# A change to a kernel

A Trainium2 kernel in raw Bass. Each change is traced through the code before it is run; then its result is given, and at the end why.

## The inputs

From the reference program:

~~~python
D_MODEL = 1024
BATCH = 1
SEQ = 512
DEPTH = 1
DEC_BATCH = 1
DEC_SEQ = 32
PAST_LEN = 1024
CHUNK = 64
Q_BLOCK = 128
EPS = 1e-6
ROPE_THETA = 10000.0
A_WIDTH = D_MODEL // 2
A_HD = 64
A_HEADS = A_WIDTH // A_HD
A_KV = 2
IDX_HEADS = 4
IDX_DIM = 64
INDEX_TOPK = 256
B_WIDTH = D_MODEL - A_WIDTH
B_HEADS = 4
B_DV = B_WIDTH // B_HEADS
B_DK = B_DV // 2
GATE_RANK = 16
GATE_TAU = 16.0
N_EXPERTS = 32
TOP_K = 4
D_FF = D_MODEL
SWIGLU_LIMIT = 7.0
SWIGLU_ALPHA = 1.702
MOE_BLOCK = 128
IN_WIDTHS = (A_HEADS * A_HD, A_KV * A_HD, A_KV * A_HD, IDX_HEADS * IDX_DIM, IDX_DIM, IDX_HEADS,
             B_HEADS * B_DK, B_HEADS * B_DK, B_HEADS * B_DV, GATE_RANK, B_WIDTH)
D_IN = sum(IN_WIDTHS)
kernel_name = 'hybrid_dsa_gla_moe_stream_step'
_drawn_inputs = setup_inputs
def setup_inputs(seed: int = 0) -> dict:
    key = jax.random.key(seed)
    ks = jax.random.split(key, 32)
    def nrm(k, shape, scale):
        return jax.random.normal(k, shape, jnp.float32) * scale
    d_mix = A_WIDTH + B_WIDTH
    return {
        'x_prompt': nrm(ks[0], (BATCH, SEQ, D_MODEL), 1.0),
        'x_sample': nrm(ks[1], (DEC_BATCH, DEC_SEQ, D_MODEL), 1.0),
        'cache_k': nrm(ks[2], (DEPTH, DEC_BATCH, PAST_LEN, A_KV, A_HD), 1.0),
        'cache_v': nrm(ks[3], (DEPTH, DEC_BATCH, PAST_LEN, A_KV, A_HD), 1.0),
        'cache_kidx': nrm(ks[4], (DEPTH, DEC_BATCH, PAST_LEN, IDX_DIM), 1.0),
        'state_gla': nrm(ks[5], (DEPTH, DEC_BATCH, B_HEADS, B_DK, B_DV), 0.3),
        'c_prompt': nrm(ks[6], (BATCH, D_MODEL), 1.0),
        'c_sample': nrm(ks[7], (DEC_BATCH, D_MODEL), 1.0),
        'w_mod': nrm(ks[8], (DEPTH, D_MODEL, 6 * D_MODEL), 0.5 * D_MODEL ** -0.5),
        'b_mod': nrm(ks[9], (DEPTH, 6 * D_MODEL), 0.02),
        'g_mix': 1.0 + nrm(ks[10], (DEPTH, D_MODEL), 0.02),
        'g_ffn': 1.0 + nrm(ks[11], (DEPTH, D_MODEL), 0.02),
        'w_in': nrm(ks[12], (DEPTH, D_MODEL, D_IN), D_MODEL ** -0.5),
        'gla_w_gate': nrm(ks[13], (DEPTH, GATE_RANK, B_HEADS * B_DK), GATE_RANK ** -0.5),
        'gla_b_gate': nrm(ks[14], (DEPTH, B_HEADS * B_DK), 0.1),
        'gla_g_out': 1.0 + nrm(ks[15], (DEPTH, B_DV), 0.02),
        'w_out': nrm(ks[16], (DEPTH, d_mix, D_MODEL), d_mix ** -0.5),
        'w_router': nrm(ks[17], (DEPTH, D_MODEL, N_EXPERTS), D_MODEL ** -0.5),
        'b_router': nrm(ks[18], (DEPTH, N_EXPERTS), 0.01),
        'w_gate_up': nrm(ks[19], (DEPTH, N_EXPERTS, D_MODEL, 2 * D_FF), D_MODEL ** -0.5),
        'b_gate_up': nrm(ks[20], (DEPTH, N_EXPERTS, 2 * D_FF), 0.01),
        'w_down': nrm(ks[21], (DEPTH, N_EXPERTS, D_FF, D_MODEL), D_FF ** -0.5),
        'b_down': nrm(ks[22], (DEPTH, N_EXPERTS, D_MODEL), 0.01),
        'w_mod_final': nrm(ks[23], (D_MODEL, 2 * D_MODEL), 0.5 * D_MODEL ** -0.5),
        'b_mod_final': nrm(ks[24], (2 * D_MODEL,), 0.02),
        'g_final': 1.0 + nrm(ks[25], (D_MODEL,), 0.02),
    }
def setup_inputs(seed=0):
    import zlib
    import numpy as np
    out = dict(_drawn_inputs(seed))
    spreads = {}
    factors = {'state_gla': 3.443,
     'g_ffn': 3.746,
     'gla_g_out': 8.0,
     'b_router': 6.035,
     'b_gate_up': 8.0,
     'b_down': 64.0,
     'g_final': 8.437,
     'b_mod_final': 2.897}
    for name, (base, spread) in spreads.items():
        noise = np.random.default_rng([zlib.crc32(name.encode()), seed]).standard_normal(out[name].shape)
        drawn = base * np.exp(spread * noise) if base else spread * noise
        out[name] = __import__('jax').numpy.asarray(drawn.astype(out[name].dtype))
    for name, factor in factors.items():
        out[name] = (out[name] * factor).astype(out[name].dtype)
    return out
~~~

## The kernel

This version passes the check below. Parts that the changes do not touch are left out, as marked.

~~~python
from contextlib import ExitStack
import concourse.bass as bass
from concourse import mybir
F32 = mybir.dt.float32
I32 = mybir.dt.int32
U32 = mybir.dt.uint32
ALU = mybir.AluOpType
ACT = mybir.ActivationFunctionType
AX = mybir.AxisListType
P = 128
D = 1024
KD = D // P
SEQ, DEC, PAST = 512, 32, 1024
NTOK = SEQ + DEC
T = 5
ROWS = [P, P, P, P, DEC]
TOK = [0, 128, 256, 384, 512]
SAMPLE = 4
HD = 64
NH, NIH, NBH, DV = 8, 4, 4, 128
NKEYS = [128, 256, 384, 512, PAST + DEC]
TOPK_PROMPT, TOPK_SAMPLE = min(256, SEQ // 4), min(256, (PAST + DEC) // 4)
CHUNK = 64
NE, TOPE = 32, 4
GT = 32
WIDE, NARROW, LARGEST = 22, 9, 22
GROUPS = [3] * WIDE + [4] + [2] * NARROW
FIRST = [sum(GROUPS[:b]) for b in range(NE + 1)]
GMAX = max(GROUPS)
NB = FIRST[NE]
NOV = 57
NG = NB + NOV
TABW = NG + GMAX
NO_ROW = (1 << 20) - 1
BLOCKS = NTOK // GT
AHEAD = 2
EPS = 1e-6
NEG = -3.0e38
MASKED = -1.0e30
CW = 512
SLOT = KD * CW
FRONT_RING = 3
GUC, DNC = 4, 2
QUARTERS, QW = 4, D // 4
LIMIT, ALPHA = 7.0, 1.702
QA, KA, VA, QI, KI, WI, QG, KG, VG, LR, RG = 0, 512, 640, 768, 1024, 1088, 1092, 1348, 1604, 2116, 2132
ORDER = [SAMPLE, 0, 1, 2, 3]
PAIRS = NH // 2
UNITS = [(SAMPLE, 0), (SAMPLE, 1)] + [(t, h) for t in range(4) for h in range(PAIRS)]
LAST = [PAIRS - 1] * 4 + [1]
NORM_VAR = ("pv", 2, 1)
NORM_USE = [("pv", 2, 2), ("pv", 2, 3), ("pv", 3, 0), ("pv", 3, 1), ("pv", 3, 2)]
UNIT = {x: u for u, x in enumerate(UNITS)}
SEG = NKEYS[SAMPLE] // 4
EARLY_MODS, MODS = 4, 16
def front_chunks():
    c = [("mod", n) for n in range(EARLY_MODS)]
    c += [(x, 0) for x in ("qi", "kv", "qa", "qkg", "vg", "rg")]
    c += [("mod", n) for n in range(EARLY_MODS, MODS)]
    return c + [("out", 0), ("out", 1)]
def top_k_plan():
    plan = {}
    def after(step, *atoms):
        plan.setdefault(step, []).extend(atoms)
# ... lines 65 to 125 left out
STEPS = steps()
TOP_K = top_k_plan()
JOB = {s: j for j, s in enumerate(STEPS)}
NJOBS = len(STEPS)
class Carver:
    def __init__(self, ap, words):
        self.ap, self.at, self.words = ap, 0, words
    def take(self, words):
        assert self.at + words <= self.words, (self.at, words, self.words)
        self.at += words
        return self.ap[:, self.at - words:self.at]
def build(nc, a, outs):
# ... lines 138 to 140 left out
    with ctx:
        def sem(name):
            return ctx.enter_context(nc.semaphore(name))
        def dram(name, shape, dt=F32):
            return nc.dram_tensor(name, shape, dt, kind="Internal").ap()
# ... lines 146 to 150 left out
        RAW, KEEP, WORK = 3 * SLOT, 1340, 27176
        keep_t = ctx.enter_context(nc.sbuf_tensor("keep", [P, KEEP], F32))
        AREA = RAW + FRONT_RING * SLOT + WORK
        with ExitStack() as front:
            raw_ring = front.enter_context(nc.sbuf_tensor("raw_ring", [P, RAW], F32))
            ring = front.enter_context(nc.sbuf_tensor("front_ring", [P, FRONT_RING * SLOT], F32))
            work_t = front.enter_context(nc.sbuf_tensor("work", [P, WORK], F32))
        with ExitStack() as experts:
            EX_WORDS, EX_TABLES = 9344, 9048
            assert (2 * GUC + DNC) * SLOT + EX_WORDS <= AREA
            gu0_t = experts.enter_context(nc.sbuf_tensor("gu_even", [P, GUC * SLOT], F32))
            dn_t = experts.enter_context(nc.sbuf_tensor("down_w", [P, DNC * SLOT], F32))
            gu1_t = experts.enter_context(nc.sbuf_tensor("gu_odd", [P, GUC * SLOT], F32))
            ex_t = experts.enter_context(nc.sbuf_tensor("expert_work", [P, EX_WORDS], F32))
        EARLY_AT = (GUC + DNC) * SLOT
        FIN_WORDS = EARLY_AT + GUC * SLOT
        with nc.sbuf_tensor("final_work", [P, FIN_WORDS], F32) as fin_t:
            pass
        psum = ctx.enter_context(nc.psum_tensor("psum", [P, 8, 512], F32))
        def wslot(n):
            return ring[:, n * SLOT:(n + 1) * SLOT].rearrange("p (k n) -> p k n", k=KD)
        def gu_slot(par, c):
            return (gu0_t, gu1_t)[par][:, c * SLOT:(c + 1) * SLOT].rearrange("p (k n) -> p k n", k=2)
        def dn_slot(c):
            return dn_t[:, c * SLOT:(c + 1) * SLOT].rearrange("p (k n) -> p k n", k=4)
        keep = Carver(keep_t, KEEP)
        ident = keep.take(P)
        before = keep.take(P)
# ... lines 179 to 192 left out
        by_place = keep.take(NE).bitcast(I32)
# ... lines 194 to 229 left out
        STAGE = 9280
# ... lines 231 to 291 left out
        first_of, limit_of, place_of, tie = op.take(NE), op.take(NE), op.take(NE), op.take(NE)
# ... lines 293 to 332 left out
        loaded = [sem(f"loaded{n}") for n in range(FRONT_RING)]
        gu_in = [[sem(f"gu_in{par}{c}") for c in range(GUC)] for par in range(2)]
        dn_in = [sem(f"dn_in{c}") for c in range(DNC)]
        gu_ready, gu_done = sem("gu_ready"), sem("gu_done")
        dn_ready, dn_done = sem("dn_ready"), sem("dn_done")
        consts = sem("consts")
        c_in, x_in, cache_in, tabs_in = sem("c_in"), sem("x_in"), sem("cache_in"), sem("tabs_in")
# ... lines 340 to 369 left out
        gathered, xgT_ready = sem("gathered"), sem("xgT_ready")
# ... lines 371 to 382 left out
        FIN_DMAS = 7 + T
# ... lines 384 to 387 left out
        def note(eng, s):
            eng.sem_inc(s, 1)
        ROWS_S_DMAS, ROW_DMAS, ROUTER_DMAS, ROW_MODS = 4, 4, 2, 10
        BIAS_DMAS = 2
        class Order:
            def __init__(self, eng, s):
                self.eng, self.s, self.n = eng, s, 0
            def __call__(self, ins):
                self.n = self.n + 1
                ins.then_inc(self.s, 1)
                self.eng.wait_ge(self.s, self.n)
        def bank(j, b=0):
            return psum[:, 2 * (j % 4) + b, :]
        def group(j):
            return psum[:, 2 * (j % 4):2 * (j % 4) + 2, :].rearrange("p b n -> p (b n)")
        def down_sum(g_):
            return psum[:, GMAX + g_, 0:QW]
        SPAN = {"qi": 81, "kv": 64, "qa": P, "vg": P, "rg": P, "y": P}
        def halves(ap):
            return ap.rearrange("p (b n) -> p b n", b=2)
        def turned(j):
            return psum[:, 2 * (j % 4):2 * (j % 4) + 2, 0:NTOK // 2]
        def filled(eng, j):
            eng.wait_ge(psum_filled, j + 1)
        def in_sbuf(eng, step):
            j = JOB[step]
            eng.wait_ge(psum_drained[j % 4], j // 4 + 1)
        def free_group(eng, j):
            if j >= 4:
                eng.wait_ge(psum_drained[j % 4], j // 4)
        chunks = front_chunks()
        CH = {c: n for n, c in enumerate(chunks)}
        NCH = len(chunks)
# ... lines 421 to 435 left out
        def chunk_in(eng, c):
            eng.wait_ge(loaded[CH[c] % FRONT_RING], need[CH[c]])
# ... lines 438 to 444 left out
        def x_rows(t):
            return x_s if t == SAMPLE else x_p[TOK[t]:TOK[t] + P, :]
# ... lines 447 to 461 left out
        def _(sp):
            sp.dma_start(bias64[0:48, :], a["b_mod"][0].rearrange("(m n) -> m n", n=P)).then_inc(bias_rows_in, 16)
            sp.dma_start(bias64[48:64, :], a["b_mod_final"].rearrange("(m n) -> m n", n=P)).then_inc(bias_rows_in, 16)
            for n, c in enumerate(chunks):
# ... lines 466 to 469 left out
                for at_, w, src in chunk_cols(c):
                    sp.dma_start(wslot(s)[:, :, at_:at_ + w], src).then_inc(loaded[s], 16)
                if c == ("mod", 3):
                    sp.dma_start(ckidx, a["cache_kidx"][0, 0].rearrange("(t p) n -> p t n", p=P)).then_inc(kidx_in, 16)
# ... lines 474 to 481 left out
            def load_gu(par, c, e):
                src = w_gu[bass.ds(e, 1), :, 2 * c:2 * c + 2, :].rearrange("e p k n -> p (e k) n")
                sp.dma_start(gu_slot(par, c), src).then_inc(gu_in[par][c], 16)
            def load_dn(c, e):
                src = w_dn[bass.ds(e, 1), :, 4 * c:4 * c + 4, :].rearrange("e p k n -> p (e k) n")
                sp.dma_start(dn_slot(c), src).then_inc(dn_in[c], 16)
            def bias_rows(e):
                at_ = slice(0, P, GT)
                sp.dma_start(brow[at_, 0:2 * QW].rearrange("u (t n) -> u t n", t=2),
                             a["b_gate_up"][0][bass.ds(e, 1), :].rearrange("e (t u n) -> (e u) t n", t=2, u=QUARTERS)).then_inc(bias_in, 16)
                sp.dma_start(brow[at_, 2 * QW:3 * QW],
                             a["b_down"][0][bass.ds(e, 1), :].rearrange("e (u n) -> (e u) n", u=QUARTERS)).then_inc(bias_in, 16)
            def next_bias(b, e):
                sp.wait_ge(bias_ready, b + 1)
                bias_rows(e)
            def next_gu(b, par, e):
                for c in range(GUC):
                    sp.wait_ge(gu_done, b * GUC + c + 1)
                    load_gu(par, c, e)
            def next_dn(b, e):
                for c in range(DNC):
                    sp.wait_ge(dn_done, b * DNC + c + 1)
                    load_dn(c, e)
            for t in range(T):
# ... lines 506 to 539 left out
            bias_rows(0)
            in_sbuf(sp, ("over",))
            def at_place(b):
                return sp.value_load(by_place[0:1, bass.ds(b, 1)], min_val=0, max_val=NE - 1)
            with sp.Fori(0, NE // 2 - 1) as p_:
                for par in range(2):
                    e = at_place(p_ * 2 + par + 1)
                    next_bias(p_ * 2 + par, e)
                    next_gu(p_ * 2 + par, par, at_place(p_ * 2 + par + 2))
                    next_dn(p_ * 2 + par, e)
            e = at_place(NE - 1)
            next_bias(NE - 2, e)
            next_dn(NE - 2, e)
            n_over = sp.value_load(over[0:1, NOV:NOV + 1], min_val=0, max_val=NOV)
            first = sp.value_load(over[0:1, 0:1], min_val=0, max_val=NE - 1)
            next_bias(NE - 1, first)
            with sp.If(n_over > 0):
                next_gu(NE - 2, 0, first)
                next_dn(NE - 1, first)
                next_bias(NE, sp.value_load(over[0:1, 1:2], min_val=0, max_val=NE - 1))
                with sp.If(n_over > 1):
# ... lines 561 to 571 left out
            for t in range(T):
                R = ROWS[t]
# ... lines 574 to 581 left out
        def _(act_e):
            order = Order(act_e, act_s)
            sc = nc.scalar
            def leave(dst, j, t, lo_, n, fn=ACT.Copy):
                if t != SAMPLE:
                    return sc.activation(dst, bank(j)[0:ROWS[t], lo_:lo_ + n], fn)
                w = SPAN[STEPS[j][0]]
                for q in range(4):
                    x, y = max(lo_, q * w), min(lo_ + n, (q + 1) * w)
                    if x < y:
                        ins = sc.activation(dst[:, x - lo_:y - lo_], bank(j)[32 * q:32 * q + DEC, x - q * w:y - q * w], fn)
                return ins
# ... lines 594 to 608 left out
            for j, s in enumerate(STEPS):
# ... lines 610 to 612 left out
                R = ROWS[t] if t < T else 0
# ... lines 614 to 780 left out
                if s == NORM_VAR:
                    act_e.wait_ge(o_var, 1)
                    sc.activation(rr4, vv4, ACT.Sqrt).then_inc(o_sqrt, 1)
            def gate_sigmoid(n):
                act_e.wait_ge(gate_added, n + 1)
                sc.activation(es, gu_s[:, 0:QW], ACT.Sigmoid, scale=ALPHA).then_inc(gate_sig, 1)
            act_e.wait_ge(routed, 1)
            order(sc.activation(table_pull, ones[:, 0:1], ACT.Sigmoid))
            act_e.wait_ge(gates_made, 1)
            for i, t in enumerate(ORDER):
                act_e.dma_start(gates_dram[TOK[t]:TOK[t] + ROWS[t], :],
                                gates[0:ROWS[t], TOPE * i:TOPE * (i + 1)]).then_inc(gates_stored, 16)
            with act_e.Fori(0, WIDE) as b:
                for g_ in range(3):
                    gate_sigmoid(b * 3 + g_)
            for g_ in range(4):
                gate_sigmoid(FIRST[LARGEST] + g_)
            with act_e.Fori(0, NARROW) as b:
                for g_ in range(2):
                    gate_sigmoid(b * 2 + (FIRST[LARGEST + 1] + g_))
            act_e.wait_ge(gu_done, NE * GUC)
            act_e.wait_ge(gates_stored, 16 * T)
            act_e.dma_start(gate_rows[0:BLOCKS, :], gates_dram.rearrange("(b t) k -> b (t k)", t=GT)).then_inc(gate_rows_in, 16)
# ... lines 804 to 811 left out
            with act_e.If(n_over > 0):
                with act_e.Fori(0, n_over) as j:
                    gate_sigmoid(j + NB)
            act_e.wait_ge(ys_stored[1], 16 * sum(GROUPS[1::2]))
            act_e.wait_ge(ys_stored[0], n_over * 16 + 16 * sum(GROUPS[0::2]))
            act_e.wait_ge(gathered, (n_over + (NB + AHEAD)) * 16)
            act_e.wait_ge(bias_in, (n_over + NE + 1) * (BIAS_DMAS * 16))
            act_e.wait_ge(bias_ready, n_over + NE + 1)
            act_e.wait_ge(dn_done, (n_over + NE) * DNC)
            note(act_e, experts_done)
            for t in range(T):
# ... lines 823 to 828 left out
        def _(dve):
            order = Order(dve, dve_s)
            v = nc.vector
            def inv_sqrt(out, root, var, n, rows, spare=r2):
                o, r, x = out[0:rows, n], root[0:rows, n], var[0:rows, n]
                order(v.reciprocal(o, r))
                tmp = spare[0:rows, 0:o.shape[1]]
                order(v.tensor_tensor(tmp, o, o, ALU.mult))
                order(v.tensor_tensor(tmp, tmp, x, ALU.mult))
                order(v.tensor_scalar(tmp, tmp, -0.5, 1.5, ALU.mult, ALU.add))
                order(v.tensor_tensor(o, o, tmp, ALU.mult))
# ... lines 840 to 843 left out
            def x_scaled():
                dve.wait_ge(x_sq, 1)
                v.tensor_scalar(vv[:, 0:T], ss[:, 0:T], 1.0 / D, EPS, ALU.mult, ALU.add).then_inc(x_var, 1)
                dve.wait_ge(x_sqrt, 1)
                inv_sqrt(r3, rr, vv, slice(0, T), P)
                for t in range(T):
                    v.tensor_scalar(xs5[0:ROWS[t], t, :], xs5[0:ROWS[t], t, :], r3[0:ROWS[t], t:t + 1], None,
                                    ALU.mult).then_inc(x_norm, 1)
# ... lines 852 to 901 left out
            def rope(R, t, H, src, dst, tmp):
                x = src.rearrange("p (h d) -> p h d", h=H)
                o = dst.rearrange("p (h d) -> p h d", h=H)
                m = tmp.rearrange("p (h d) -> p h d", h=H)
                order(v.tensor_tensor(o, x, cs[0:R, t, 0:64].unsqueeze(1).to_broadcast([R, H, 64]), ALU.mult))
                for a_, b_ in ((0, 32), (32, 0)):
                    order(v.tensor_tensor(m[:, :, a_:a_ + 32], x[:, :, b_:b_ + 32],
                                          cs[0:R, t, 64 + a_:96 + a_].unsqueeze(1).to_broadcast([R, H, 32]), ALU.mult))
                return v.tensor_tensor(o, o, m, ALU.add)
            def gla_norm(s):
# ... lines 912 to 914 left out
                if s in NORM_USE:
# ... lines 916 to 920 left out
                    R = ROWS[t]
# ... lines 922 to 930 left out
            def dve_step(j, s):
# ... lines 932 to 935 left out
                R = ROWS[t] if t < T else 0
# ... lines 937 to 985 left out
                elif kind == "z":
                    filled(dve, j)
                    Z, B = gT2[:, 0:NTOK], bT[:, t, :]
# ... lines 989 to 1204 left out
                    def each(x):
                        return x.unsqueeze(1).to_broadcast([P, T, NE])
# ... lines 1207 to 1254 left out
            def turn_tokens(n_end, groups, par):
                dve.wait_ge(gathered, n_end * 16)
                dve.sem_inc(turn_settled, 1)
                v.transpose(xgT[par][:, 0:groups].rearrange("p g k n -> p (g k) n"),
                            xg[:, 0:groups * QW].rearrange("p (g f k) -> p g k f", g=groups, k=KD)).then_inc(xgT_ready, 1)
# ... lines 1260 to 1276 left out
            def rows_out(n, g_, par):
                v.tensor_tensor(ysb[par][g_], down_sum(g_), bias_b[:, 2 * QW:3 * QW], ALU.add).then_inc(ys_ready, 1)
            def spread_bias(b, rows_before):
                dve.wait_ge(ys_ready, rows_before + 1)
                dve.wait_ge(bias_in, (b + 1) * (BIAS_DMAS * 16))
                dve.sem_inc(bias_here, 1)
                v.stream_shuffle(bias_b, brow, [0] * 32).then_inc(bias_ready, 1)
            def expert_dve(b, par, n, before_, rows_kept, groups, groups_next):
                dve.wait_ge(bias_ready, b + 1)
                for g_ in range(groups):
                    if g_ < groups - 1:
                        dve.wait_ge(gu_ready, before_ + g_ + 1)
                    else:
                        dve.wait_ge(gu_done, (b + 1) * GUC)
                    gated(n + g_, g_)
                turn_tokens(n + (groups + groups_next), groups_next, 1 - par)
                if rows_kept is not None:
                    dve.wait_ge(ys_stored[par], rows_kept * 16)
                for g_ in range(groups):
                    if g_ < groups - 1:
                        dve.wait_ge(dn_ready, before_ + g_ + 1)
                    else:
                        dve.wait_ge(dn_done, (b + 1) * DNC)
                    rows_out(n + g_, g_, par)
                spread_bias(b + 1, n + groups)
# ... lines 1302 to 1309 left out
            order(v.tensor_tensor(gates.rearrange("p (t n) -> p t n", t=T), e4.rearrange("p (t n) -> p t n", t=T),
                                  gs1.unsqueeze(2).to_broadcast([P, T, TOPE]), ALU.mult))
            note(dve, gates_made)
            for b in range(2):
                expert_dve(b, b, FIRST[b], FIRST[b] - b, None, 3, 3)
            with dve.Fori(0, WIDE // 2 - 2) as p_:
                for par in range(2):
                    b = 2 + par
                    expert_dve(p_ * 2 + b, par, p_ * 6 + FIRST[b], p_ * 4 + (FIRST[b] - b), p_ * 3 + 3, 3, 3)
            b = WIDE - 2
            expert_dve(b, 0, FIRST[b], FIRST[b] - b, 3 * (b // 2), 3, 3)
            expert_dve(b + 1, 1, FIRST[b + 1], FIRST[b + 1] - b - 1, 3 * (b // 2), 3, 4)
            b = LARGEST
            kept = [sum(GROUPS[0:b:2]), sum(GROUPS[1:b:2])]
            expert_dve(b, 0, FIRST[b], FIRST[b] - b, kept[0], 4, 2)
            expert_dve(b + 1, 1, FIRST[b + 1], FIRST[b + 1] - b - 1, kept[1], 2, 2)
            b = LARGEST + 2
            kept = [sum(GROUPS[0:b:2]), sum(GROUPS[1:b:2])]
            with dve.Fori(0, NARROW // 2) as p_:
                for par in range(2):
                    expert_dve(p_ * 2 + (b + par), par, p_ * 4 + FIRST[b + par], p_ * 2 + (FIRST[b + par] - b - par),
                               p_ * 2 + kept[par], 2, 2)
            in_sbuf(dve, ("over",))
            n_over = dve.value_load(over[0:1, NOV:NOV + 1], min_val=0, max_val=NOV)
            with dve.If(n_over > 0):
                with dve.Fori(0, n_over) as jj:
                    dve.wait_ge(bias_ready, jj + NE + 1)
                    dve.wait_ge(gu_done, (jj + NE + 1) * GUC)
                    gated(jj + NB, 0)
                    dve.wait_ge(gathered, jj * 16 + (NB + AHEAD + 1) * 16)
                    dve.sem_inc(turn_settled, 1)
                    v.transpose(xgT[0][:, 0], xg[:, 0:QW].rearrange("p (f k) -> p k f", k=KD)).then_inc(xgT_ready, 1)
                    dve.wait_ge(ys_stored[0], jj * 16 + 16 * sum(GROUPS[0::2]))
                    dve.wait_ge(dn_done, (jj + NE + 1) * DNC)
                    rows_out(jj + NB, 0, 0)
                    spread_bias(jj + NE + 1, jj + (NB + 1))
# ... lines 1346 to 1353 left out
            def combine(t):
                R = ROWS[t]
                row = fS if t == SAMPLE else fP
                x2, o = xf[t][0:R, :], fo[t][0:R, :]
                dve.wait_ge(f_sum, t + 1)
                order(v.tensor_tensor(o, group(t)[0:R, :], row[0][0:R, :], ALU.mult))
                v.tensor_tensor(x2, x2, o, ALU.add).then_inc(f_made, 1)
            def last_norm(t):
                R = ROWS[t]
# ... lines 1363 to 1380 left out
        def _(pool):
# ... lines 1382 to 1406 left out
            def rope(R, t, H, src, dst):
                x = src.rearrange("p (h d) -> p h d", h=H)
                o = dst if len(dst.shape) == 3 else dst.rearrange("p (h d) -> p h d", h=H)
                m = rope_p[0:R, 0:H * 64].rearrange("p (h d) -> p h d", h=H)
                order(g.tensor_tensor(o, x, cs[0:R, t, 0:64].unsqueeze(1).to_broadcast([R, H, 64]), ALU.mult))
                for a_, b_ in ((0, 32), (32, 0)):
                    order(g.tensor_tensor(m[:, :, a_:a_ + 32], x[:, :, b_:b_ + 32],
                                          cs[0:R, t, 64 + a_:96 + a_].unsqueeze(1).to_broadcast([R, H, 32]), ALU.mult))
                return g.tensor_tensor(o, o, m, ALU.add)
            for j, s in enumerate(STEPS):
                kind = s[0]
                t = s[1] if len(s) > 1 else 0
                R = ROWS[t] if t < T else 0
# ... lines 1420 to 1461 left out
                elif kind == "catT" and t == ORDER[0]:
# ... lines 1463 to 1470 left out
                    order(g.iota(iota_g, pattern=[[1, NG]], base=0, channel_multiplier=0, allow_small_or_imprecise_dtypes=True))
                    order(g.iota(iota_r, pattern=[[1, GT]], base=0, channel_multiplier=0,
                                 allow_small_or_imprecise_dtypes=True))
                    for x, step in ((first_of, 3 * GT), (limit_of, 3 * GT), (place_of, 1)):
                        top = GT * GROUPS[LARGEST]
                        lo_, mid, hi_ = {3 * GT: (0, GT * FIRST[2], GT * FIRST[LARGEST + 1]), 1: (0, 2, LARGEST + 1)}[step]
                        if x is limit_of:
                            lo_, mid, hi_ = lo_ + 3 * GT, mid + 3 * GT, hi_ + 2 * GT
                        for at_, n, first, by in ((0, 2, lo_, step), (3, WIDE - 2, mid, step),
                                                  (LARGEST + 1, NARROW, hi_, 1 if x is place_of else 2 * GT)):
                            order(g.iota(x[:, at_:at_ + n], pattern=[[by, n]], base=first, channel_multiplier=0,
                                         allow_small_or_imprecise_dtypes=True))
                        order(g.memset(x[:, 2:3], float({0: GT * FIRST[LARGEST], 1: GT * FIRST[LARGEST] + top, 2: LARGEST}[
                            0 if x is first_of else 1 if x is limit_of else 2])))
                    order(g.iota(tie, pattern=[[-1, NE]], base=0, channel_multiplier=0, allow_small_or_imprecise_dtypes=True))
                    order(g.memset(tie[:, 0:1], 4.0 * GT * NTOK))
                    order(g.memset(tie[:, 1:2], 2.0 * GT * NTOK))
# ... lines 1488 to 1503 left out
            def settle():
                pool.sem_inc(pool_settled, 1)
            def gather(first, n, before_):
                g.tensor_copy(idx_now[:, 0:n], tab[:, bass.ds(first, n)]).then_inc(idx_copied, 1)
                pool.wait_ge(idx_copied, before_ + 1)
                settle()
                for g_ in range(n):
                    g.indirect_dma_start(xg[:, g_ * QW:(g_ + 1) * QW], None, h_quarters,
                                         bass.IndirectOffsetOnAxis(idx_now[:, g_:g_ + 1], 0),
                                         bounds_check=QUARTERS * NTOK - 1, oob_is_err=False).then_inc(gathered, 16)
            def store_rows(b, n, groups, par):
                pool.wait_ge(ys_ready, n + 2)
                g.tensor_copy(out_now[par][:, 0:groups], tab_out[:, bass.ds(n, groups)]).then_inc(out_copied, 1)
                pool.wait_ge(out_copied, b + 1)
                for g_ in range(groups):
                    if g_ > 0:
                        pool.wait_ge(ys_ready, n + (g_ + 2))
                    settle()
                    g.indirect_dma_start(ys_quarters, bass.IndirectOffsetOnAxis(out_now[par][:, g_:g_ + 1], 0), ysb[par][g_], None,
                                         bounds_check=QUARTERS * TOPE * NTOK - 1, oob_is_err=False).then_inc(ys_stored[par], 16)
            in_sbuf(pool, ("table",))
            pool.wait_ge(xg_clear, 1)
            gather(0, GROUPS[0], 0)
            def expert_pool(b, par, n, groups, groups_next):
                pool.wait_ge(xgT_ready, b + 1)
                settle()
                gather(n + groups, groups_next, b + 1)
                store_rows(b, n, groups, par)
            with pool.Fori(0, WIDE // 2 - 1) as p_:
                for par in range(2):
                    expert_pool(p_ * 2 + par, par, p_ * 6 + 3 * par, 3, 3)
            for b in range(WIDE - 2, LARGEST + 2):
                expert_pool(b, b % 2, FIRST[b], GROUPS[b], GROUPS[b + 1])
            with pool.Fori(0, NARROW // 2) as p_:
                for par in range(2):
                    b = LARGEST + 2 + par
                    expert_pool(p_ * 2 + b, par, p_ * 4 + FIRST[b], 2, 2)
            in_sbuf(pool, ("over",))
            n_over = pool.value_load(over[0:1, NOV:NOV + 1], min_val=0, max_val=NOV)
            with pool.If(n_over > 0):
                with pool.Fori(0, n_over) as jj:
                    pool.wait_ge(xgT_ready, jj + NE + 1)
                    settle()
                    gather(jj + (NB + 1), 1, jj + (NE + 1))
# ... lines 1548 to 1553 left out
        def _(pe):
            mm, tr = nc.tensor.matmul, nc.tensor.transpose
            def sample_product(j, b, xT, w):
                n = SPAN[STEPS[j][0]]
                for k in range(KD):
                    for q in range(4):
                        last = mm(bank(j, b)[32 * q:32 * q + DEC, 0:n], lhsT=xT[:, k, SEQ:NTOK], rhs=w[:, k, q * n:(q + 1) * n],
                                  start=(k == 0), stop=(k == KD - 1))
                return last
            def fill(dst, n):
                for _ in range(n):
                    mm(dst[:, 0:P], lhsT=ident, rhs=before, start=True, stop=True)
            pe.wait_ge(consts, 2)
            pe.wait_ge(c_silu, 1)
            for j, s in enumerate(STEPS):
                kind = s[0]
                t = s[1] if len(s) > 1 else 0
                R = ROWS[t] if t < T else 0
# ... lines 1572 to 1664 left out
                elif kind == "gs":
                    pe.wait_ge(gla_made, 8)
                    S = min(CHUNK, R)
# ... lines 1668 to 1678 left out
                elif kind == "gst":
                    in_sbuf(pe, ("kd", t))
                    S = min(CHUNK, R)
# ... lines 1682 to 1686 left out
                elif kind == "gi":
# ... lines 1688 to 1691 left out
                    S = min(CHUNK, R)
# ... lines 1693 to 1700 left out
                elif kind == "go":
                    in_sbuf(pe, ("gs", t))
                    S = min(CHUNK, R)
# ... lines 1704 to 1809 left out
            def gate_up(g_, par, c, xT):
                for k in (2 * c, 2 * c + 1):
                    w = gu_slot(par, c)[:, k % 2, :].rearrange("p (x n) -> p x n", x=2)
                    for u in range(QUARTERS):
                        last = mm(psum[GT * u:GT * u + GT, g_, :], lhsT=xT[:, g_, k, :], rhs=w[:, :, u * QW:(u + 1) * QW],
                                  start=(k == 0), stop=(k == KD - 1))
                return last
            def down(g_, c):
                for k in range(4 * c, 4 * c + 4):
                    for u in range(QUARTERS):
                        last = mm(down_sum(g_)[GT * u:GT * u + GT, :], lhsT=actT[g_][:, k, :],
                                  rhs=dn_slot(c)[:, k % 4, u * QW:(u + 1) * QW], start=(k == 0), stop=(k == KD - 1))
                return last
            def expert_pe(b, par, use_gu, n, groups):
                for c in range(GUC):
                    pe.wait_ge(gu_in[par][c], use_gu * 16 + 16)
                    for g_ in range(groups):
                        last = gate_up(g_, par, c, xgT[par])
                        if g_ == groups - 1:
                            last.then_inc(gu_done, 1)
                        elif c == GUC - 1:
                            last.then_inc(gu_ready, 1)
                for g_ in range(groups):
                    pe.wait_ge(actT_ready, n + g_ + 1)
                    if g_ == 0:
                        pe.wait_ge(ys_ready, n + 1)
                    for c in range(DNC):
                        if g_ == 0:
                            pe.wait_ge(dn_in[c], b * 16 + 16)
                        last = down(g_, c)
                        if g_ == groups - 1:
                            last.then_inc(dn_done, 1)
                    if g_ < groups - 1:
                        last.then_inc(dn_ready, 1)
            in_sbuf(pe, ("over",))
            in_sbuf(pe, ("rt", T - 1))
            fill(psum[:, 0, :], 28)
            with pe.Fori(0, WIDE // 2) as p_:
                for par in range(2):
                    pe.wait_ge(xgT_ready, p_ * 2 + par + 1)
                    expert_pe(p_ * 2 + par, par, p_, p_ * 6 + 3 * par, 3)
            for b in (LARGEST, LARGEST + 1):
                pe.wait_ge(xgT_ready, b + 1)
                expert_pe(b, b % 2, b // 2, FIRST[b], GROUPS[b])
            with pe.Fori(0, NARROW // 2) as p_:
                for par in range(2):
                    b = LARGEST + 2 + par
                    pe.wait_ge(xgT_ready, p_ * 2 + (b + 1))
                    expert_pe(p_ * 2 + b, par, p_ + b // 2, p_ * 4 + FIRST[b], 2)
            in_sbuf(pe, ("over",))
            n_over = pe.value_load(over[0:1, NOV:NOV + 1], min_val=0, max_val=NOV)
            with pe.If(n_over > 0):
                with pe.Fori(0, n_over) as jj:
                    pe.wait_ge(xgT_ready, jj + NE + 1)
                    expert_pe(jj + NE, 0, jj + NE // 2, jj + NB, 1)
            pe.wait_ge(gate_rows_in, 16)
            tr(bank(3)[:, 0:BLOCKS], gate_rows[0:BLOCKS, :], ident[0:BLOCKS, 0:BLOCKS]).then_inc(gate_turned, 1)
            fill(psum[:, 0, :], 45)
# ... lines 1868 to 1878 left out
INS = ["x_prompt", "x_sample", "cache_k", "cache_v", "cache_kidx", "state_gla", "c_prompt", "c_sample", "w_mod", "b_mod",
       "g_mix", "g_ffn", "w_in", "gla_w_gate", "gla_b_gate", "gla_g_out", "w_out", "w_router", "b_router", "w_gate_up",
       "b_gate_up", "w_down", "b_down", "w_mod_final", "b_mod_final", "g_final"]
OUTS = [(1, SEQ, D), (1, DEC, D), (1, 1, SEQ, 2, HD), (1, 1, SEQ, 2, HD), (1, 1, SEQ, HD), (1, 1, NBH, HD, DV),
        (1, 1, DEC, 2, HD), (1, 1, DEC, 2, HD), (1, 1, DEC, HD), (1, 1, NBH, HD, DV)]
def rope_table(np):
    half = HD // 2
    inv = (10000.0 ** (-np.arange(half, dtype=np.float64) / half)).astype(np.float32)
    pos = np.concatenate([np.arange(SEQ), PAST + np.arange(DEC)]).astype(np.float32)
    ang = (pos[:, None] * inv[None, :]).astype(np.float64)
    return np.concatenate([np.cos(ang), np.cos(ang), -np.sin(ang), np.sin(ang)], 1).astype(np.float32)
def kernel(**inputs):
# ... lines 1891 to 1898 left out
    for name, x in arrays.items():
        aps[name[3:]] = nc.dram_tensor(name, x.shape, mybir.dt.from_np(x.dtype), kind="ExternalInput").ap()
    outs = [nc.dram_tensor(f"out_{i}", shape, F32, kind="ExternalOutput").ap() for i, shape in enumerate(OUTS)]
# ... lines 1902 to 1905 left out
~~~

## The check

Each version is built for the chip and then run in the instruction-level simulator with its race detector on. The run must end, and the outputs must be finite and agree with the reference within bounds. A version can fail by a data race, a semaphore race, a deadlock, NaN or inf, wrong values, a read of memory that it has not written, or a refusal by the build. The simulator fills memory that was never written with NaN and refuses most reads of bytes that still belong to an earlier tile. The race detector takes semaphore waits and drains, with what follows from them, as order. Queue order serves between TensorE's matmuls and transposes, except in the row-tile case below; on another engine it does not order a compute instruction's write after an earlier compute instruction's read, whatever the distance. It also counts as data races, when nothing orders them, two engines on one PSUM bank and 32-partition quadrant, reads included; two matmuls from different row tiles of one tiling mode into one bank and quadrant; and two Pool instructions in which different Q7 cores both read or both write the same 16 partitions, the cores being counted from each operand's start partition. A wait on an engine's compute instruction covers its earlier compute instructions. Most reads of SBUF or PSUM bytes last written under another tensor's name are refused, padding included.

## Change 1, to the kernel above

~~~diff
--- before.py
+++ after.py
@@ -23,8 +23,9 @@
 CHUNK = 64
 NE, TOPE = 32, 4
 GT = 32
-WIDE, NARROW, LARGEST = 22, 9, 22
-GROUPS = [3] * WIDE + [4] + [2] * NARROW
+CYCLES, CYCLE = 6, [3, 3, 3, 2]
+GROUPS = [3] * 4 + CYCLE * CYCLES + [4] + [2] * 3
+LARGEST = GROUPS.index(4)
 FIRST = [sum(GROUPS[:b]) for b in range(NE + 1)]
 GMAX = max(GROUPS)
 NB = FIRST[NE]
@@ -171,8 +172,8 @@
             return ring[:, n * SLOT:(n + 1) * SLOT].rearrange("p (k n) -> p k n", k=KD)
         def gu_slot(par, c):
             return (gu0_t, gu1_t)[par][:, c * SLOT:(c + 1) * SLOT].rearrange("p (k n) -> p k n", k=2)
-        def dn_slot(c):
-            return dn_t[:, c * SLOT:(c + 1) * SLOT].rearrange("p (k n) -> p k n", k=4)
+        def dn_slot(c, home):
+            return home[:, c * SLOT:(c + 1) * SLOT].rearrange("p (k n) -> p k n", k=4)
         keep = Carver(keep_t, KEEP)
         ident = keep.take(P)
         before = keep.take(P)
@@ -333,6 +334,7 @@
         loaded = [sem(f"loaded{n}") for n in range(FRONT_RING)]
         gu_in = [[sem(f"gu_in{par}{c}") for c in range(GUC)] for par in range(2)]
         dn_in = [sem(f"dn_in{c}") for c in range(DNC)]
+        dn_last_in = [sem(f"dn_last_in{c}") for c in range(DNC)]
         gu_ready, gu_done = sem("gu_ready"), sem("gu_done")
         dn_ready, dn_done = sem("dn_ready"), sem("dn_done")
         consts = sem("consts")
@@ -482,9 +484,9 @@
             def load_gu(par, c, e):
                 src = w_gu[bass.ds(e, 1), :, 2 * c:2 * c + 2, :].rearrange("e p k n -> p (e k) n")
                 sp.dma_start(gu_slot(par, c), src).then_inc(gu_in[par][c], 16)
-            def load_dn(c, e):
+            def load_dn(c, e, home=dn_t, arrived=dn_in):
                 src = w_dn[bass.ds(e, 1), :, 4 * c:4 * c + 4, :].rearrange("e p k n -> p (e k) n")
-                sp.dma_start(dn_slot(c), src).then_inc(dn_in[c], 16)
+                sp.dma_start(dn_slot(c, home), src).then_inc(arrived[c], 16)
             def bias_rows(e):
                 at_ = slice(0, P, GT)
                 sp.dma_start(brow[at_, 0:2 * QW].rearrange("u (t n) -> u t n", t=2),
@@ -540,20 +542,22 @@
             bias_rows(0)
             in_sbuf(sp, ("over",))
             def at_place(b):
-                return sp.value_load(by_place[0:1, bass.ds(b, 1)], min_val=0, max_val=NE - 1)
-            with sp.Fori(0, NE // 2 - 1) as p_:
-                for par in range(2):
-                    e = at_place(p_ * 2 + par + 1)
-                    next_bias(p_ * 2 + par, e)
-                    next_gu(p_ * 2 + par, par, at_place(p_ * 2 + par + 2))
-                    next_dn(p_ * 2 + par, e)
+                return sp.value_load(by_place[0:1, b:b + 1], min_val=0, max_val=NE - 1)
+            for b in range(NE - 2):
+                e = at_place(b + 1)
+                next_bias(b, e)
+                next_gu(b, b % 2, at_place(b + 2))
+                next_dn(b, e)
             e = at_place(NE - 1)
             next_bias(NE - 2, e)
-            next_dn(NE - 2, e)
+            for c in range(DNC):
+                sp.wait_ge(gu_done, (NE - 2) * GUC + c + 1)
+                load_dn(c, e, gu0_t, dn_last_in)
             n_over = sp.value_load(over[0:1, NOV:NOV + 1], min_val=0, max_val=NOV)
             first = sp.value_load(over[0:1, 0:1], min_val=0, max_val=NE - 1)
             next_bias(NE - 1, first)
             with sp.If(n_over > 0):
+                sp.wait_ge(dn_done, NE * DNC)
                 next_gu(NE - 2, 0, first)
                 next_dn(NE - 1, first)
                 next_bias(NE, sp.value_load(over[0:1, 1:2], min_val=0, max_val=NE - 1))
@@ -790,14 +794,8 @@
             for i, t in enumerate(ORDER):
                 act_e.dma_start(gates_dram[TOK[t]:TOK[t] + ROWS[t], :],
                                 gates[0:ROWS[t], TOPE * i:TOPE * (i + 1)]).then_inc(gates_stored, 16)
-            with act_e.Fori(0, WIDE) as b:
-                for g_ in range(3):
-                    gate_sigmoid(b * 3 + g_)
-            for g_ in range(4):
-                gate_sigmoid(FIRST[LARGEST] + g_)
-            with act_e.Fori(0, NARROW) as b:
-                for g_ in range(2):
-                    gate_sigmoid(b * 2 + (FIRST[LARGEST + 1] + g_))
+            for n in range(NB):
+                gate_sigmoid(n)
             act_e.wait_ge(gu_done, NE * GUC)
             act_e.wait_ge(gates_stored, 16 * T)
             act_e.dma_start(gate_rows[0:BLOCKS, :], gates_dram.rearrange("(b t) k -> b (t k)", t=GT)).then_inc(gate_rows_in, 16)
@@ -1310,25 +1308,9 @@
             order(v.tensor_tensor(gates.rearrange("p (t n) -> p t n", t=T), e4.rearrange("p (t n) -> p t n", t=T),
                                   gs1.unsqueeze(2).to_broadcast([P, T, TOPE]), ALU.mult))
             note(dve, gates_made)
-            for b in range(2):
-                expert_dve(b, b, FIRST[b], FIRST[b] - b, None, 3, 3)
-            with dve.Fori(0, WIDE // 2 - 2) as p_:
-                for par in range(2):
-                    b = 2 + par
-                    expert_dve(p_ * 2 + b, par, p_ * 6 + FIRST[b], p_ * 4 + (FIRST[b] - b), p_ * 3 + 3, 3, 3)
-            b = WIDE - 2
-            expert_dve(b, 0, FIRST[b], FIRST[b] - b, 3 * (b // 2), 3, 3)
-            expert_dve(b + 1, 1, FIRST[b + 1], FIRST[b + 1] - b - 1, 3 * (b // 2), 3, 4)
-            b = LARGEST
-            kept = [sum(GROUPS[0:b:2]), sum(GROUPS[1:b:2])]
-            expert_dve(b, 0, FIRST[b], FIRST[b] - b, kept[0], 4, 2)
-            expert_dve(b + 1, 1, FIRST[b + 1], FIRST[b + 1] - b - 1, kept[1], 2, 2)
-            b = LARGEST + 2
-            kept = [sum(GROUPS[0:b:2]), sum(GROUPS[1:b:2])]
-            with dve.Fori(0, NARROW // 2) as p_:
-                for par in range(2):
-                    expert_dve(p_ * 2 + (b + par), par, p_ * 4 + FIRST[b + par], p_ * 2 + (FIRST[b + par] - b - par),
-                               p_ * 2 + kept[par], 2, 2)
+            for b in range(NE):
+                kept = sum(GROUPS[b % 2:b:2])
+                expert_dve(b, b % 2, FIRST[b], FIRST[b] - b, kept if b > 1 else None, GROUPS[b], (GROUPS + [AHEAD])[b + 1])
             in_sbuf(dve, ("over",))
             n_over = dve.value_load(over[0:1, NOV:NOV + 1], min_val=0, max_val=NOV)
             with dve.If(n_over > 0):
@@ -1471,17 +1453,16 @@
                     order(g.iota(iota_g, pattern=[[1, NG]], base=0, channel_multiplier=0, allow_small_or_imprecise_dtypes=True))
                     order(g.iota(iota_r, pattern=[[1, GT]], base=0, channel_multiplier=0,
                                  allow_small_or_imprecise_dtypes=True))
-                    for x, step in ((first_of, 3 * GT), (limit_of, 3 * GT), (place_of, 1)):
-                        top = GT * GROUPS[LARGEST]
-                        lo_, mid, hi_ = {3 * GT: (0, GT * FIRST[2], GT * FIRST[LARGEST + 1]), 1: (0, 2, LARGEST + 1)}[step]
-                        if x is limit_of:
-                            lo_, mid, hi_ = lo_ + 3 * GT, mid + 3 * GT, hi_ + 2 * GT
-                        for at_, n, first, by in ((0, 2, lo_, step), (3, WIDE - 2, mid, step),
-                                                  (LARGEST + 1, NARROW, hi_, 1 if x is place_of else 2 * GT)):
-                            order(g.iota(x[:, at_:at_ + n], pattern=[[by, n]], base=first, channel_multiplier=0,
-                                         allow_small_or_imprecise_dtypes=True))
-                        order(g.memset(x[:, 2:3], float({0: GT * FIRST[LARGEST], 1: GT * FIRST[LARGEST] + top, 2: LARGEST}[
-                            0 if x is first_of else 1 if x is limit_of else 2])))
+                    for x, of, step in ((place_of, list(range(NE)), [1] * 5), (first_of, [GT * n for n in FIRST], [GT * n for n in GROUPS]),
+                                        (limit_of, [GT * (n + w) for n, w in zip(FIRST, GROUPS)], [GT * n for n in GROUPS])):
+                        wide, cycle, narrow = step[2], of[8] - of[4], of[NE - 1] - of[NE - 2]
+                        inner = x[:, 5:5 + 3 * CYCLES].rearrange("p (a b) -> p a b", b=3)
+                        for out, first, pattern in ((x[:, 0:2], of[0], [[wide, 2]]), (x[:, 3:5], of[2], [[wide, 2]]),
+                                                    (inner, of[4], [[cycle, CYCLES], [wide, 3]]),
+                                                    (x[:, 5 + 3 * CYCLES:5 + 4 * CYCLES], of[7], [[cycle, CYCLES]]),
+                                                    (x[:, NE - 3:NE], of[NE - 3], [[narrow, 3]])):
+                            order(g.iota(out, pattern=pattern, base=first, channel_multiplier=0, allow_small_or_imprecise_dtypes=True))
+                        order(g.memset(x[:, 2:3], float(of[LARGEST])))
                     order(g.iota(tie, pattern=[[-1, NE]], base=0, channel_multiplier=0, allow_small_or_imprecise_dtypes=True))
                     order(g.memset(tie[:, 0:1], 4.0 * GT * NTOK))
                     order(g.memset(tie[:, 1:2], 2.0 * GT * NTOK))
@@ -1529,15 +1510,8 @@
                 settle()
                 gather(n + groups, groups_next, b + 1)
                 store_rows(b, n, groups, par)
-            with pool.Fori(0, WIDE // 2 - 1) as p_:
-                for par in range(2):
-                    expert_pool(p_ * 2 + par, par, p_ * 6 + 3 * par, 3, 3)
-            for b in range(WIDE - 2, LARGEST + 2):
-                expert_pool(b, b % 2, FIRST[b], GROUPS[b], GROUPS[b + 1])
-            with pool.Fori(0, NARROW // 2) as p_:
-                for par in range(2):
-                    b = LARGEST + 2 + par
-                    expert_pool(p_ * 2 + b, par, p_ * 4 + FIRST[b], 2, 2)
+            for b in range(NE):
+                expert_pool(b, b % 2, FIRST[b], GROUPS[b], (GROUPS + [AHEAD])[b + 1])
             in_sbuf(pool, ("over",))
             n_over = pool.value_load(over[0:1, NOV:NOV + 1], min_val=0, max_val=NOV)
             with pool.If(n_over > 0):
@@ -1814,13 +1788,13 @@
                         last = mm(psum[GT * u:GT * u + GT, g_, :], lhsT=xT[:, g_, k, :], rhs=w[:, :, u * QW:(u + 1) * QW],
                                   start=(k == 0), stop=(k == KD - 1))
                 return last
-            def down(g_, c):
+            def down(g_, c, home):
                 for k in range(4 * c, 4 * c + 4):
                     for u in range(QUARTERS):
                         last = mm(down_sum(g_)[GT * u:GT * u + GT, :], lhsT=actT[g_][:, k, :],
-                                  rhs=dn_slot(c)[:, k % 4, u * QW:(u + 1) * QW], start=(k == 0), stop=(k == KD - 1))
+                                  rhs=dn_slot(c, home)[:, k % 4, u * QW:(u + 1) * QW], start=(k == 0), stop=(k == KD - 1))
                 return last
-            def expert_pe(b, par, use_gu, n, groups):
+            def expert_pe(b, par, use_gu, n, groups, dn_home, dn_arrived, dn_uses):
                 for c in range(GUC):
                     pe.wait_ge(gu_in[par][c], use_gu * 16 + 16)
                     for g_ in range(groups):
@@ -1835,8 +1809,8 @@
                         pe.wait_ge(ys_ready, n + 1)
                     for c in range(DNC):
                         if g_ == 0:
-                            pe.wait_ge(dn_in[c], b * 16 + 16)
-                        last = down(g_, c)
+                            pe.wait_ge(dn_arrived[c], dn_uses * 16)
+                        last = down(g_, c, dn_home)
                         if g_ == groups - 1:
                             last.then_inc(dn_done, 1)
                     if g_ < groups - 1:
@@ -1844,24 +1818,18 @@
             in_sbuf(pe, ("over",))
             in_sbuf(pe, ("rt", T - 1))
             fill(psum[:, 0, :], 28)
-            with pe.Fori(0, WIDE // 2) as p_:
-                for par in range(2):
-                    pe.wait_ge(xgT_ready, p_ * 2 + par + 1)
-                    expert_pe(p_ * 2 + par, par, p_, p_ * 6 + 3 * par, 3)
-            for b in (LARGEST, LARGEST + 1):
+            for b in range(NE):
                 pe.wait_ge(xgT_ready, b + 1)
-                expert_pe(b, b % 2, b // 2, FIRST[b], GROUPS[b])
-            with pe.Fori(0, NARROW // 2) as p_:
-                for par in range(2):
-                    b = LARGEST + 2 + par
-                    pe.wait_ge(xgT_ready, p_ * 2 + (b + 1))
-                    expert_pe(p_ * 2 + b, par, p_ + b // 2, p_ * 4 + FIRST[b], 2)
+                if b < NE - 1:
+                    expert_pe(b, b % 2, b // 2, FIRST[b], GROUPS[b], dn_t, dn_in, b + 1)
+                else:
+                    expert_pe(b, b % 2, b // 2, FIRST[b], GROUPS[b], gu0_t, dn_last_in, 1)
             in_sbuf(pe, ("over",))
             n_over = pe.value_load(over[0:1, NOV:NOV + 1], min_val=0, max_val=NOV)
             with pe.If(n_over > 0):
                 with pe.Fori(0, n_over) as jj:
                     pe.wait_ge(xgT_ready, jj + NE + 1)
-                    expert_pe(jj + NE, 0, jj + NE // 2, jj + NB, 1)
+                    expert_pe(jj + NE, 0, jj + NE // 2, jj + NB, 1, dn_t, dn_in, jj + NE)
             pe.wait_ge(gate_rows_in, 16)
             tr(bank(3)[:, 0:BLOCKS], gate_rows[0:BLOCKS, :], ident[0:BLOCKS, 0:BLOCKS]).then_inc(gate_turned, 1)
             fill(psum[:, 0, :], 45)
~~~

### Trace

1. Hunks in diff order.
 - `GROUPS`, `LARGEST`: the per-place tile counts and the place of the 4-tile expert.
 - `dn_slot(c, home)`: adds a choice of SBUF tensor.
 - `dn_last_in`: two new semaphores.
 - `load_dn`: takes `home` and `arrived`.
 - SP expert loop: unrolled; the last down weights go to `gu0_t`; a new wait on `dn_done` sits in the overflow branch.
 - ACT: 88 static `gate_sigmoid` calls.
 - DVE: static `expert_dve` calls, with `kept` computed.
 - Pool iotas: `first_of`, `limit_of`, `place_of`.
 - Pool expert loop: unrolled.
 - PE: `down` and `expert_pe` take home, semaphore and use count; the loop is unrolled; the overflow use count becomes `jj + NE`.

2. Sizes. The new list has 4 + 24 + 1 + 3 = 32 places. Its sum is 12 + 6·11 + 4 + 6 = 88, and the old one was 66 + 4 + 18 = 88. So `NB`, `NG` and `TABW` are unchanged. `LARGEST` = 28, even, as 22 was. `xgT[0]`, `ysb[0]` and `out_now[0]` held four groups before; place 27 turns into `xgT[1 - 1]`, again buffer 0. No buffer of parity 1 sees four groups.

3. Do the iotas cover all 32 ranks? Columns 0:2, 3:5, 5:23 (`5 + 3 * CYCLES` = 23), 23:29, 29:32, and the memset at 2:3. Together they cover 0..31 once.
 - `place_of`: wide = 1, cycle = 8 − 4 = 4, narrow = 1. Ranks 0,1 get 0,1; ranks 3,4 get 2,3; ranks 5..22 get 4,5,6, 8,9,10, ..., 24,25,26; ranks 23..28 get 7, 11, ..., 27; ranks 29..31 get 29..31; rank 2 gets 28. This is a permutation.
 - `first_of`: wide = 96, cycle = 32·11 = 352, narrow = 64. Rank 5 has 32·12 = 384 and rank 8 has 736 = 32·FIRST[8] (23). Rank 23 has 32·FIRST[7] = 32·21, then steps of 352 to FIRST[11] = 32. Correct.
 - `limit_of`: `of[8] - of[4]` = 32·(26 − 15) = 352. Place 7 has 32·23, width two tiles. `of[28]` adds four tiles. `narrow` is 64 on equal widths. Correct.

 The widths by rank are the same as before: ranks 3..22 three tiles, 23..31 two, rank 2 four, ranks 0 and 1 three. The overflow count is therefore unchanged, and `NOV` = 57 keeps its margin.

4. Is the 3-D iota legal? `inner` is [128, 6, 3], with pattern `[[cycle, CYCLES], [wide, 3]]`, i.e. counts 6 and 3. Partitions come from dim 0 only, and later dims stay in the 18 columns. Each is wrapped in `order`, so the Pool instructions are separated by waits. Values stay below 2^24.

5. SP loop, old trips 0..29. The new `range(NE - 2)` is also 0..29. Trip 0: expert at place 1, `next_bias(0)`, gu of place 2 into parity 0, dn of place 1. Trip 15: gu of place 17 into parity 1. Trip 29: bias and dn of place 30, gu of place 31 into parity 1. `at_place` is now a static slice of `by_place`, after `in_sbuf(sp, ("over",))` as before. The unrolling makes about 60 `value_load` calls where there were a handful; the register allocation of the builder is not shown, so this stays a small open risk.

6. The new home. Does the DMA of place 31's down chunk c overwrite gate-up weights still being read? Place 30 is parity 0, so it reads `gu0_t`. PE increments `gu_done` on the last group's last matmul of each chunk, and chunk c of place 30 gives 30·4 + c + 1 = 121, 122. SP waits `(NE - 2) * GUC + c + 1` = 121, 122 and then writes slot c. A down chunk is 4·1024 words = 4096 = `SLOT`, exactly one slot. Slots 2 and 3, still read at that moment, are not touched. Earlier groups' matmuls for chunk c precede the incrementing one; the Trainium skill's tensor-engine page states that matmuls complete in program order. The overwrite is ordered.

7. Who reads it? PE at b = 31 gets `gu0_t, dn_last_in, 1`, waiting 16 on each `dn_last_in[c]`. Each receives one DMA of 16, a full count, which the Trainium skill's DMA page requires. Write and read both use `gu0_t`, so the name rule holds. The reads are SBUF moving operands of the same shape as before.

8. Does the overflow branch reuse `gu0_t` safely? `next_gu(NE - 2, 0, first)` waits only `gu_done` 121..124, which would not cover PE's down reads of place 31. The added `sp.wait_ge(dn_done, NE * DNC)` = 64 precedes it. dn_done increments twice per place on the last group, so 64 means every down matmul of place 31 is finished. That closes the overwrite.

9. Use counts. `dn_in[c]` receives place 0 initially and places 1..30 from trips 0..29: 31 loads, PE waiting (b + 1)·16, up to 31·16. `next_dn(NE - 1, first)` is the 32nd; PE at jj = 0 waits `(jj + NE) * 16` = 32·16. At jj = 1 it waits 33·16. This matches one load less than before. `gu_in[0]`: places 0, 2, ..., 30 give 16 loads; overflow waits jj + 16, plus one, = 17. `gu_in[1]` at place 31: 15 + 1 = 16 loads. Later overflow loads lie partly in lines 561-571, left out; they go through the defaults of `load_dn` if they use `next_dn`.

10. Could the new SP wait for 64 hang? PE's place 31 down needs `actT_ready`, hence `bias_ready` 32, from `spread_bias(31)` at the end of DVE's place 30. Its bias rows were issued by `next_bias(NE - 2, e)`. DVE at place 30 needs dn of place 30 (trip 29) and `gathered`. The DVE's `spread_bias(32)` wants 33 bias loads; `next_bias(NE - 1, first)` is issued before the `If`. Pool for b = 31 gathers two tiles as `AHEAD`, giving `gathered` (88 + 2), what `turn_tokens` asks. Nothing in that chain waits on what SP issues after the 64.

11. DVE counts. `kept` for b = 2 is GROUPS[0] = 3, for b = 3 GROUPS[1] = 3, for b = 9 the sum of places 1,3,5,7 = 3+3+3+2 = 11. Pool's `ys_stored[par]` at that point is exactly 11·16. `before_` = FIRST[b] − b equals the sum of (groups − 1), the `gu_ready` and `dn_ready` count. For b = 8: 23 − 8 = 15; seven threes give 14, one two gives 1: 15. Correct.

12. Transitions 3→2→3 are new in the middle. PE reads `xgT[par]` group 2 at place 8; DVE turned three groups at b = 7 since `GROUPS[8]` = 3, from `xg` gathered with three indices by Pool at b = 7. `idx_copied` waits b + 2, one per gather. The fourth `xg` quarter is first gathered for place 28, with earlier contents from whatever `xg_clear` covers, as when it was place 22. PSUM: gate banks 0..3, down banks 4..7; PE enters the next place only after all `actT_ready`, and down after `ys_ready` n + 1, both by FIRST[b]. ACT's 88 calls match n = 0..87.

13. The final area. `fin_t` overlays `gu_even`, `down_w` and `gu_odd`; the early part begins at `EARLY_AT`, the start of `gu_odd`. ACT opens it at `gu_done` 128, and `gu_odd` is untouched by the new home. The lower part is behind `experts_done`, which follows `dn_done` (n_over + 32)·2, so it covers place 31's reads of `gu0_t`. Some SP lines there are left out.

14. Weighing. The riskiest new access is the down load into `gu0_t` and its later replacement; it is closed by `sp.wait_ge(gu_done, (NE - 2) * GUC + c + 1)` before and `sp.wait_ge(dn_done, NE * DNC)` after. What remains is register pressure on SP and two more semaphores whose total is not visible. The forecast is a pass.

Verdict before the run: it passes the check (chance of passing: 85 in 100).

### Result

The version passed the check. It also gave the right result on a Trainium2 chip.

## Why change 1 passed

A near version failed with a semaphore race:

~~~text
SemaphoreRace: PE (I-16149) waits for semaphore $116 dn_in0 >= 496, which can be met by SP (I-2103) (incremented it to 496) and also by SP (I-2135) (incremented it to 512): on hardware the wait may pass after either.
~~~

From that version to this one:

~~~diff
--- before.py
+++ after.py
@@ -335,4 +335,5 @@
         gu_in = [[sem(f"gu_in{par}{c}") for c in range(GUC)] for par in range(2)]
         dn_in = [sem(f"dn_in{c}") for c in range(DNC)]
+        dn_last_in = [sem(f"dn_last_in{c}") for c in range(DNC)]
         gu_ready, gu_done = sem("gu_ready"), sem("gu_done")
         dn_ready, dn_done = sem("dn_ready"), sem("dn_done")
@@ -484,7 +485,7 @@
                 src = w_gu[bass.ds(e, 1), :, 2 * c:2 * c + 2, :].rearrange("e p k n -> p (e k) n")
                 sp.dma_start(gu_slot(par, c), src).then_inc(gu_in[par][c], 16)
-            def load_dn(c, e, home=dn_t):
+            def load_dn(c, e, home=dn_t, arrived=dn_in):
                 src = w_dn[bass.ds(e, 1), :, 4 * c:4 * c + 4, :].rearrange("e p k n -> p (e k) n")
-                sp.dma_start(dn_slot(c, home), src).then_inc(dn_in[c], 16)
+                sp.dma_start(dn_slot(c, home), src).then_inc(arrived[c], 16)
             def bias_rows(e):
                 at_ = slice(0, P, GT)
@@ -552,5 +553,5 @@
             for c in range(DNC):
                 sp.wait_ge(gu_done, (NE - 2) * GUC + c + 1)
-                load_dn(c, e, gu0_t)
+                load_dn(c, e, gu0_t, dn_last_in)
             n_over = sp.value_load(over[0:1, NOV:NOV + 1], min_val=0, max_val=NOV)
             first = sp.value_load(over[0:1, 0:1], min_val=0, max_val=NE - 1)
@@ -1794,5 +1795,5 @@
                                   rhs=dn_slot(c, home)[:, k % 4, u * QW:(u + 1) * QW], start=(k == 0), stop=(k == KD - 1))
                 return last
-            def expert_pe(b, par, use_gu, n, groups, dn_home=dn_t):
+            def expert_pe(b, par, use_gu, n, groups, dn_home, dn_arrived, dn_uses):
                 for c in range(GUC):
                     pe.wait_ge(gu_in[par][c], use_gu * 16 + 16)
@@ -1809,5 +1810,5 @@
                     for c in range(DNC):
                         if g_ == 0:
-                            pe.wait_ge(dn_in[c], b * 16 + 16)
+                            pe.wait_ge(dn_arrived[c], dn_uses * 16)
                         last = down(g_, c, dn_home)
                         if g_ == groups - 1:
@@ -1820,5 +1821,8 @@
             for b in range(NE):
                 pe.wait_ge(xgT_ready, b + 1)
-                expert_pe(b, b % 2, b // 2, FIRST[b], GROUPS[b], gu0_t if b == NE - 1 else dn_t)
+                if b < NE - 1:
+                    expert_pe(b, b % 2, b // 2, FIRST[b], GROUPS[b], dn_t, dn_in, b + 1)
+                else:
+                    expert_pe(b, b % 2, b // 2, FIRST[b], GROUPS[b], gu0_t, dn_last_in, 1)
             in_sbuf(pe, ("over",))
             n_over = pe.value_load(over[0:1, NOV:NOV + 1], min_val=0, max_val=NOV)
@@ -1826,5 +1830,5 @@
                 with pe.Fori(0, n_over) as jj:
                     pe.wait_ge(xgT_ready, jj + NE + 1)
-                    expert_pe(jj + NE, 0, jj + NE // 2, jj + NB, 1)
+                    expert_pe(jj + NE, 0, jj + NE // 2, jj + NB, 1, dn_t, dn_in, jj + NE)
             pe.wait_ge(gate_rows_in, 16)
             tr(bank(3)[:, 0:BLOCKS], gate_rows[0:BLOCKS, :], ident[0:BLOCKS, 0:BLOCKS]).then_inc(gate_turned, 1)
~~~

The easiest break is the arrival count of the last down weights. Place 31's down chunks go into `gu0_t` once `sp.wait_ge(gu_done, (NE - 2) * GUC + c + 1)` passes, at 121 and 122. Those counts come from PE's gate-up work on place 30, before PE waits for place 30's own down weights. Both loads can then be in flight together.

The near version put both on `dn_in[c]`. PE's wait for place 30 was `b * 16 + 16` = 496. The message says `dn_in0 >= 496` can be met by the increment to 496 and also by the one to 512. Likely these are the loads of place 30 and place 31.

The passing version sends the last load to `dn_last_in`, awaited at 16, so `dn_in[c]` ends at 496 until the overflow load. That 32nd load follows `sp.wait_ge(dn_done, NE * DNC)` = 64, hence PE's wait for 496.

In the kernel before the change, `next_dn(NE - 2, e)` waited for `dn_done` 61 and 62, which follow PE's waits on place 30.

The deciding rule is in the message. The Trainium skill's DMA page agrees: two DMAs in flight on one semaphore can fill each other's count, so each in-flight slot needs its own. The near version on a chip: not run.

The trace in hindsight. The forecast was right. Step 7 comes nearest to deciding it: one DMA of 16 per `dn_last_in[c]`. It never asks why `dn_in` could not serve, so the danger that the near version shows is left unnamed, and step 14 ranks the overwrite of `gu0_t` as riskiest instead. Steps 6 and 8 close that overwrite correctly, and step 9's 31 loads, with a 32nd in the overflow, recount right. Steps 9 and 13 lean on left-out SP lines, and step 12 on the unseen `xg_clear`. The build and run settle step 5's doubt about registers and step 14's about the number of semaphores.

To carry over. When a change lets a DMA start on an earlier signal than before, check whether the previous DMA on the same semaphore may still be in flight; if so, and a wait counts the previous one without the later one, give the later one its own semaphore, with every later count recounted, or issue it only behind that wait.
